# A change to a kernel

A Trainium2 kernel in Tile. Each change is traced through the code before it is run; then its result is given, and at the end why.

## The inputs

From the reference program:

~~~python
D_MODEL = 2048
BATCH = 1
SEQ = 256
DEPTH = 2
ATT_HEAD_DIM = 64
ATT_SLOTS = 8
DILATION_PAIRS = ((128, 1), (512, 4), (2048, 16))
N_DIL = len(DILATION_PAIRS)
ATT_HEADS = ATT_SLOTS * N_DIL
ATT_WIDTH = ATT_HEADS * ATT_HEAD_DIM
ATT_OUT = ATT_SLOTS * ATT_HEAD_DIM
SSD_HEAD_DIM = 64
SSD_INNER = D_MODEL // 2
SSD_HEADS = SSD_INNER // SSD_HEAD_DIM
SSD_GROUPS = 2
SSD_HPG = SSD_HEADS // SSD_GROUPS
SSD_STATE = 128
SSD_CONV = 5
SSD_CHUNK = 128
CONV_CH = SSD_INNER + 2 * SSD_GROUPS * SSD_STATE
POOL_WINDOWS = (2, 4, 8, 16)
POOL_GROUP = D_MODEL // 16
POOL_WIDTH = POOL_GROUP * len(POOL_WINDOWS)
MIX_WIDTH = ATT_OUT + SSD_INNER + POOL_WIDTH
IN_SIZES = (ATT_WIDTH, ATT_WIDTH, ATT_WIDTH, SSD_INNER, CONV_CH, 2 * SSD_HEADS, POOL_WIDTH)
IN_WIDTH = sum(IN_SIZES)
D_FF = -(-8 * D_MODEL // (3 * 256)) * 256
RMS_EPS = 1e-6
NEG_INF = -1e30
kernel_name = "hybrid_dilated_ssd_pool_encoder"
_drawn_inputs = setup_inputs
def setup_inputs(seed: int = 0) -> dict:
    key = jax.random.key(seed)
    ks = jax.random.split(key, 20)
    f32 = jnp.float32
    nrm = lambda k, shape, scale: jax.random.normal(k, shape, f32) * scale
    dt0 = jnp.exp(jax.random.uniform(ks[6], (DEPTH, 2, SSD_HEADS), f32) * (math.log(0.1) - math.log(0.001))
                  + math.log(0.001))
    return {
        "x": nrm(ks[0], (BATCH, SEQ, D_MODEL), 1.0),
        "norm1_w": 1.0 + nrm(ks[1], (DEPTH, D_MODEL), 0.02),
        "w_in": nrm(ks[2], (DEPTH, D_MODEL, IN_WIDTH), D_MODEL ** -0.5),
        "conv_w": nrm(ks[3], (DEPTH, SSD_CONV, CONV_CH), SSD_CONV ** -0.5),
        "conv_b": nrm(ks[4], (DEPTH, CONV_CH), 0.02),
        "dt_bias": dt0 + jnp.log(-jnp.expm1(-dt0)),
        "a_log": jnp.log(jax.random.uniform(ks[7], (DEPTH, 2, SSD_HEADS), f32, 1.0, 16.0)),
        "d_skip": 1.0 + nrm(ks[8], (DEPTH, SSD_HEADS), 0.02),
        "ssd_norm_w": 1.0 + nrm(ks[9], (DEPTH, SSD_INNER), 0.02),
        "pool_w": nrm(ks[10], (DEPTH, len(POOL_WINDOWS), POOL_GROUP, POOL_GROUP), POOL_GROUP ** -0.5),
        "pool_scale": 1.0 + nrm(ks[11], (DEPTH, POOL_WIDTH), 0.02),
        "w_out": nrm(ks[12], (DEPTH, MIX_WIDTH, D_MODEL), MIX_WIDTH ** -0.5),
        "norm2_w": 1.0 + nrm(ks[13], (DEPTH, D_MODEL), 0.02),
        "w_gate": nrm(ks[14], (DEPTH, D_MODEL, D_FF), D_MODEL ** -0.5),
        "w_up": nrm(ks[15], (DEPTH, D_MODEL, D_FF), D_MODEL ** -0.5),
        "w_down": nrm(ks[16], (DEPTH, D_FF, D_MODEL), D_FF ** -0.5),
        "final_norm_w": 1.0 + nrm(ks[17], (D_MODEL,), 0.02),
    }
def setup_inputs(seed=0):
    import zlib
    import numpy as np
    out = dict(_drawn_inputs(seed))
    spreads = {}
    factors = {'d_skip': 6.145,
     'ssd_norm_w': 3.456,
     'pool_scale': 5.417,
     'norm2_w': 3.356,
     'final_norm_w': 2.826}
    for name, (base, spread) in spreads.items():
        noise = np.random.default_rng([zlib.crc32(name.encode()), seed]).standard_normal(out[name].shape)
        drawn = base * np.exp(spread * noise) if base else spread * noise
        out[name] = __import__('jax').numpy.asarray(drawn.astype(out[name].dtype))
    for name, factor in factors.items():
        out[name] = (out[name] * factor).astype(out[name].dtype)
    return out
~~~

## The kernel

This version passes the check below. Parts that the changes do not touch are left out, as marked.

~~~python
from contextlib import ExitStack
import numpy as np
import concourse.bass as bass
import concourse.tile as tile
from concourse import mybir
F32 = mybir.dt.float32
F32R = mybir.dt.float32r
AF = mybir.ActivationFunctionType
ALU = mybir.AluOpType
L = 2
T = 256
KT = 16
D = 2048
DFF = 5632
PARTS = (4, 4, 3)
ATT = 1536
INNER = 1024
EPS = 1e-6
SLOT_D = [2.0 ** (-(s + 1) / 3.0) for s in range(8)]
GROUP_C = [2.0 ** (-8.0 * g / 3.0) for g in range(3)]
P_N1, P_N2, P_CW, P_CB, P_SN, P_PS, P_DT, P_NUM = 0, 16, 32, 92, 104, 112, 116, 118
C_U, C_ONE, C_LW, C_ID, C_QS, C_NUM = 0, 128, 256, 384, 512, 516
LEAD = 3
RAW_AHEAD = 2
HELD = 2
HEADS_AT = 6
CONV_ORDER = (8, 9, 10, 11, 0, 1, 2, 3, 4, 5, 6, 7)
MIX_ATT = (8, 9, 10, 14)
MIX_POOL = (15, 13, 12, 11)
def trunk(ctx, tc, xT, xin, wall, par, fin, dsk, plw, cst, dtab, rcnt, out):
    nc = tc.nc
    PE, ACT, DVE, POOL = nc.tensor, nc.scalar, nc.vector, nc.gpsimd
    const = ctx.enter_context(tc.tile_pool(name="const", bufs=1))
    xres = ctx.enter_context(tc.tile_pool(name="xres", bufs=2))
    rawp = ctx.enter_context(tc.tile_pool(name="rawp", bufs=3))
    hlp = ctx.enter_context(tc.tile_pool(name="hlp", bufs=LEAD + 2))
    s2 = ctx.enter_context(tc.tile_pool(name="s2", bufs=38))
    s1 = ctx.enter_context(tc.tile_pool(name="s1", bufs=10))
    pp = ctx.enter_context(tc.tile_pool(name="pp", bufs=4))
    ep = ctx.enter_context(tc.tile_pool(name="ep", bufs=8))
    sm = ctx.enter_context(tc.tile_pool(name="sm", bufs=2))
    accp = ctx.enter_context(tc.tile_pool(name="accp", bufs=4, space=bass.MemoryType.PSUM))
    auxp = ctx.enter_context(tc.tile_pool(name="auxp", bufs=4, space=bass.MemoryType.PSUM))
    drp = ctx.enter_context(tc.tile_pool(name="drp", bufs=2, space=bass.MemoryType.DRAM))
    ctx.enter_context(tc.manual_schedule())
    def t2(name, dt=F32):
        return s2.tile([128, 512], dt, tag="t2", name=name)
    def t1(name, dt=F32):
        return s1.tile([128, 256], dt, tag="t1", name=name)
    def t3(name, dt=F32):
        return ep.tile([128, 3, T], dt, tag="e", name=name)
    def bank(name):
        return auxp.tile([128, 512], F32, tag="aux", name=name)
    units = []
    off = 0
    def add(kind, l, j, n=KT, **kw):
        nonlocal off
        w = n * 128
        units.append(dict(kind=kind, l=l, j=j, n=n, w=w, src=wall[off:off + 128 * w].rearrange("(p w) -> p w", p=128), **kw))
        off += 128 * w
    def build_units():
        for l in range(L):
# ... lines 63 to 78 left out
            for n in range(HELD, 4):
                for q in range(4):
                    add("out", l, n, q=q, nq=4)
            f0 = 0
            for p, nf in enumerate(PARTS):
                for f in range(f0, f0 + nf):
                    for kind in ("gate", "up"):
                        for q in range(4):
                            add(kind, l, f, q=q, nq=4)
                for n in range(4):
                    for q in range(nf):
                        add("down", l, n, q=q, nq=nf, part=p, f0=f0)
                f0 += nf
    build_units()
    NU = len(units)
    raw = {}
    halves = {}
    def load(i):
        if i < NU:
            u = units[i]
            raw[i] = rawp.tile([128, 2048], F32, tag="raw", name="raw")[:, :u["w"]]
            if i == 0:
                for c in range(0, 2048, 512):
                    nc.sync.dma_start(raw[i][:, c:c + 512], u["src"][:, c:c + 512])
            else:
                nc.sync.dma_start(raw[i], u["src"])
    def prep(hx):
        i, h = divmod(hx, 2)
        if i >= NU:
            return
        n = units[i]["n"]
        s = slice(0, (n + 1) // 2 * 128) if h == 0 else slice((n + 1) // 2 * 128, n * 128)
        w = s.stop - s.start
        hi = hlp.tile([128, 1024], F32R, tag="hi", name="whi")[:, :w]
        lo = hlp.tile([128, 1024], F32R, tag="lo", name="wlo")[:, :w]
        q = 512 if i == 0 else 1024
        for c in range(0, w, q):
            e = min(c + q, w)
            r = raw[i][:, s.start + c:s.start + e]
            ACT.copy(hi[:, c:e], r)
            DVE.tensor_tensor(lo[:, c:e], r, hi[:, c:e].bitcast(F32), op=ALU.subtract)
        halves[hx] = (hi, lo)
    xs = [xres.tile([128, D], F32, tag="xs", name="xs") for _ in range(2)]
    xt = {}
    def x_load(k):
        for kk in range(k, k + 4, 2):
            t = t2("xt")
            nc.sync.dma_start(t.rearrange("p (a b) -> p a b", a=2), xT[:, kk:kk + 2])
            xt[kk], xt[kk + 1] = t[:, :T], t[:, T:]
    epst = const.tile([128, 1], F32, name="epst")
    DVE.memset(epst, EPS)
    warm = const.tile([128, 1], F32, name="warm")
    ACT.activation(warm, epst, AF.Square)
    pr = const.tile([128, L, P_NUM], F32, name="pr")
    nc.sync.dma_start(pr, par)
    for i in range(RAW_AHEAD):
        x_load(4 * i)
        load(i)
    cs = const.tile([128, C_NUM], F32, name="cs")
    ds = const.tile([128, L, 16], F32, name="ds")
    dtb = const.tile([128, 2, 512], F32, name="dtb")
    def const_load(n):
        if n == 0:
            nc.sync.dma_start(cs, cst)
        elif n == 12:
            for c in range(2):
                nc.sync.dma_start(xs[c], xin[c])
        elif n == 4:
            nc.gpsimd.dma_start(ds, dsk.partition_broadcast(128))
            nc.sync.dma_start(dtb, dtab)
    triU = cs[:, C_U:C_U + 128]
    triL = cs[:, C_LW:C_LW + 128]
    ones = cs[:, C_ONE:C_ONE + 128]
    ident = cs[:, C_ID:C_ID + 128]
    st = {}
    def xpair(k, l, off, v=None):
        if k == 0:
            st["xp"] = [None] * KT
        t = t2("xp", F32R)
        v = xt[k] if v is None else v
        w = pr[:, l, off + k:off + k + 1]
        ACT.activation(t[:, :T], v, AF.Copy, scale=w)
        DVE.scalar_tensor_tensor(t[:, T:], v, w, t[:, :T].bitcast(F32), op0=ALU.mult, op1=ALU.subtract)
        st["xp"][k] = t
    def residual(n, accs):
        for c in range(2):
            x = xs[c][:, n * 512:n * 512 + 512]
            DVE.tensor_tensor(x, x, accs[c], op=ALU.add)
    def squares(n):
        if n == 0:
            st["ssq"] = sm.tile([128, 8], F32, name="ssq", bufs=1)
        for c in range(2):
            q = t2("sq")
            ACT.activation(q, xs[c][:, n * 512:n * 512 + 512], AF.Square, accum_out=st["ssq"][:, c * 4 + n:c * 4 + n + 1])
    def xtrans_feat(n, l, off, half):
        p = bank("xf")
        for b in range(2):
            f = (4 * n + 2 * half + b) * 128
            for c in range(2):
                PE.transpose(p[:, b * T + c * 128:b * T + c * 128 + 128], xs[c][:, f:f + 128], ident)
                yield
        for b in range(2):
            xpair(4 * n + 2 * half + b, l, off, p[:, b * T:b * T + T])
    def rstd_cols():
        r = sm.tile([128, T + 4], F32, name="rbc", bufs=1)
        q = r[:, T:T + 2]
        DVE.tensor_reduce(q, st["ssq"].rearrange("p (c n) -> p c n", c=2), axis=mybir.AxisListType.X, op=ALU.add)
        ACT.activation(q, q, AF.Sqrt, scale=1.0 / D, bias=epst)
        DVE.reciprocal(q, q)
        st["r"] = r
    def rstd_rows():
        r = st["r"]
        p = bank("rr")
        for c in range(2):
            PE.matmul(p[:, c * 128:c * 128 + 128], lhsT=r[:, T + c:T + c + 1].to_broadcast([128, 128]), rhs=ident,
                      start=True, stop=True)
            yield
        ACT.copy(r[:, :T], p[:, :T])
    def rstd_parity():
        r = st["r"]
        p = bank("rp")
        for c in range(2):
            PE.matmul(p[:, c:c + 1], lhsT=r[:, c:T:2], rhs=ident[:, :1], start=True, stop=True)
            yield
        DVE.tensor_copy(r[:, T + 2:T + 4], p[:, :2])
    def sqacc(k):
        if k == 0:
            st["sa"] = t1("sa")
            ACT.activation(st["sa"], xt[0], AF.Square)
        else:
            q = t1("sq")
            ACT.activation(q, xt[k], AF.Square)
            (DVE if k == KT - 1 else POOL).tensor_tensor(st["sa"], st["sa"], q, op=ALU.add)
    def stats_pe():
        p = bank("ss")
        sa = st["sa"]
        PE.matmul(p[:, :T], lhsT=ones, rhs=sa, start=True, stop=True)
        for c in range(2):
            PE.matmul(p[:, T + c:T + c + 1], lhsT=sa[:, c * 128:(c + 1) * 128], rhs=ones[:, :1],
                      start=True, stop=True)
            PE.matmul(p[:, T + 2 + c:T + 3 + c], lhsT=sa[:, c::2], rhs=ones[:, :1], start=True, stop=True)
        r = sm.tile([128, T + 4], F32, name="rbc", bufs=1)
        ACT.activation(r, p[:, :T + 4], AF.Sqrt, scale=1.0 / D, bias=epst)
        DVE.reciprocal(r, r)
        st["r"] = r
    def comb(acc, name="cd"):
        c = t1("cc")
        ACT.copy(c, acc[:, T:])
        d = t1(name)
        DVE.tensor_tensor(d, acc[:, :T], c, op=ALU.add)
        return d
    def weights(i, k):
        nh = (units[i]["n"] + 1) // 2
        hi, lo = halves[2 * i + k // nh]
        c = slice((k % nh) * 128, (k % nh) * 128 + 128)
        return hi[:, c], lo[:, c]
    def mm_tile(acc, w, rhs, first, last):
        hi, lo = w
        if not last:
            PE.matmul(acc, lhsT=hi, rhs=rhs, start=first, stop=False)
            side_slot()
        PE.matmul(acc[:, T:], lhsT=lo, rhs=rhs[:, :T], start=False, stop=False)
        side_slot()
        if last:
            PE.matmul(acc, lhsT=hi, rhs=rhs, start=False, stop=True)
    def mm_feature(i, operand, n, mid):
        acc = accp.tile([128, 512], F32, tag="acc", name="acc")
        for k in range(n):
            mid(k)
            mm_tile(acc, weights(i, k), operand(k), k == 0, k == n - 1)
        del halves[2 * i], halves[2 * i + 1]
        return acc
    def mm_token(i, operand, parity, mid):
# ... lines 252 to 254 left out
        if q == 0:
            st["tacc", key] = [accp.tile([128, 512], F32, tag="acc", name="acc") for _ in range(2)]
# ... lines 257 to 278 left out
    def at(step, fn, *a, pos=6):
        sched.setdefault(step, []).append((pos, fn, a))
    active = []
    def run_side(step, k):
        todo = [t for t in sched.get(step, []) if t[0] == k]
        if todo:
            sched[step] = [t for t in sched[step] if t[0] != k]
            if not sched[step]:
                del sched[step]
        for _, fn, a in todo:
            g = fn(*a)
            if g is not None:
                active.append(g)
    def side_slot():
        if active:
            try:
                next(active[0])
            except StopIteration:
                active.pop(0)
                side_slot()
    def side_flush():
        while active:
            side_slot()
    def dt_evac(l, acc):
        S = st["ssd"]
# ... lines 304 to 313 left out
        S.update(xv=x, w=w, u=u, ln=ln, ev=e, da=da)
    def dt_exp(l):
        S = st["ssd"]
        w = S["w"]
        ACT.activation(w[:32], w[:32], AF.Exp)
        ea = sm.tile([128, 1], F32, name="ea")
        ACT.activation(ea[:32], pr[:32, l, P_DT + 1:P_DT + 2], AF.Exp)
        S["ea"] = ea
    def dt_ln():
        S = st["ssd"]
        u, ln = S["u"], S["ln"]
        DVE.tensor_scalar(u[:32], S["w"][:32], 1.0, None, op0=ALU.add)
        ACT.activation(ln[:32], u[:32], AF.Ln)
    def dt_fin():
        S = st["ssd"]
        x, w, u, ea, ln, e, da = (S.pop(n) for n in ("xv", "w", "u", "ea", "ln", "ev", "da"))
        DVE.tensor_scalar(e[:32], u[:32], -1.0, None, op0=ALU.add)
        DVE.tensor_tensor(e[:32], w[:32], e[:32], op=ALU.subtract)
        DVE.reciprocal(u[:32], u[:32])
        DVE.tensor_tensor(e[:32], e[:32], u[:32], op=ALU.mult)
        DVE.tensor_tensor(e[:32], e[:32], ln[:32], op=ALU.add)
        dt = w
        DVE.scalar_tensor_tensor(dt[:32], x[:32], 0.0, e[:32], op0=ALU.max, op1=ALU.add)
        DVE.tensor_scalar(da[:32], dt[:32], ea[:32], -1.0, op0=ALU.mult, op1=ALU.mult)
        S["dt"], S["da"] = dt, da
    def dt_cols():
        S = st["ssd"]
        p = bank("dtp")
        for n, src in enumerate((S["dt"], S["da"])):
            for c in range(2):
                o = (2 * n + c) * 32
                PE.transpose(p[:, o:o + 32], src[:32, c * 128:(c + 1) * 128], ident[:32, :32])
                yield
        dc = sm.tile([128, 4, 32], F32, name="dcol")
        DVE.tensor_copy(dc, p[:, :128].rearrange("p (a b) -> p a b", a=4))
        S["dcol"] = dc
        del S["dt"], S["da"]
    def cumsums():
        S = st["ssd"]
# ... lines 353 to 371 left out
        ac = sm.tile([128, 2, 32], F32, name="acol")
        DVE.tensor_copy(ac, p[:, :64].rearrange("p (a b) -> p a b", a=2))
        nb = sm.tile([128, 32], F32, name="nbias")
# ... lines 375 to 378 left out
        dr = drp.tile([16, 512], F32, name="rowd")
        nc.gpsimd.dma_start(dr, rows[:16])
        S.update(ac=ac, nb=nb, dr=dr)
    def conv(l, j, acc):
        S = st["ssd"]
        d = comb(acc)
        pad = pp.tile([128, 272], F32, tag="pad", name="pad")
        POOL.memset(pad[:, 0:2], 0.0)
        POOL.memset(pad[:, T + 2:T + 4], 0.0)
        POOL.tensor_tensor(pad[:, 2:T + 2], d, st["r"][:, :T], op=ALU.mult)
        S["pad", j] = pad
    def conv_tap0(l, j):
        S = st["ssd"]
        a = t1("cv")
        w = P_CW + 5 * j
        ACT.activation(a, S["pad", j][:, 0:T], AF.Copy, scale=pr[:, l, w:w + 1])
        S["cv", j] = a
    def conv_taps(l, j):
        S = st["ssd"]
        pad, a = S.pop(("pad", j)), S["cv", j]
        w = P_CW + 5 * j
        for m in range(1, 5):
            DVE.scalar_tensor_tensor(a, pad[:, m:m + T], pr[:, l, w + m:w + m + 1], a, op0=ALU.mult, op1=ALU.add)
    def conv_silu(l, j):
        S = st["ssd"]
        if j < 8:
            o = t1("xf")
            S["xf", j] = o
        else:
            g = (j - 8) % 2
            if j < 10:
                S["bc", g] = t2("bc")
            o = S["bc", g][:, (j - 8) // 2 * T:(j - 8) // 2 * T + T]
        ACT.activation(o, S.pop(("cv", j)), AF.Silu, bias=pr[:, l, P_CB + j:P_CB + j + 1])
    def cb(g):
        S = st["ssd"]
# ... lines 415 to 426 left out
    def xtrans(j):
        S = st["ssd"]
        xf = S.pop(("xf", j))
# ... lines 430 to 440 left out
    def row_load(h):
        S = st["ssd"]
        t = t2("rowb")
        nc.gpsimd.dma_start(t, S["dr"][h].partition_broadcast(128))
        S["row", h] = t
    def decay(h):
        S = st["ssd"]
        row = S.pop(("row", h))
        e = t3("e").rearrange("p a (c b) -> p (a c) b", c=2)
        ac = S["ac"]
        f, b = h, 16 + h
        POOL.tensor_scalar(e[:, 0], row[:, 0:128], ac[:, 0, f:f + 1], 0.0, op0=ALU.subtract, op1=ALU.min)
        POOL.tensor_scalar(e[:, 2], row[:, 128:256], ac[:, 1, f:f + 1], 0.0, op0=ALU.subtract, op1=ALU.min)
        POOL.tensor_scalar(e[:, 3], row[:, 256:384], ac[:, 0, b:b + 1], 0.0, op0=ALU.subtract, op1=ALU.min)
        POOL.tensor_scalar(e[:, 5], row[:, 384:512], ac[:, 1, b:b + 1], 0.0, op0=ALU.subtract, op1=ALU.min)
        S["e", h] = (e, row)
    def decay_exp(h):
        S = st["ssd"]
        e, row = S["e", h]
        nb = S["nb"]
        f, b = h, 16 + h
        ACT.activation(e[:, 1], row[:, 128:256], AF.Exp, bias=nb[:, f:f + 1])
        ACT.activation(e[:, 4], row[:, 256:384], AF.Exp, bias=nb[:, b:b + 1])
        for o in (0, 3):
            v = e[:, o:o + 3:2]
            ACT.activation(v, v, AF.Exp)
        S["e", h] = e
    def gmat(h):
        S = st["ssd"]
# ... lines 470 to 473 left out
        def stt(o, s, msk):
            DVE.scalar_tensor_tensor(o, o, s, msk, op0=ALU.mult, op1=ALU.mult)
# ... lines 476 to 481 left out
    def ymm(h):
        S = st["ssd"]
# ... lines 484 to 495 left out
    def z_evac(g, accs):
        S = st["ssd"]
        for c in range(2):
            z = t2("zs")
            ACT.activation(z, accs[c], AF.Silu, scale=st["r"][:, T + c:T + c + 1])
            S["z", c, g] = z
    def gate_skip(l, g):
        S = st["ssd"]
        for c in range(2):
            x = S["x", c, g].rearrange("p (h e) -> p h e", h=8)
            POOL.tensor_tensor(x, x, ds[:, l, g * 8:g * 8 + 8].to_broadcast([128, 8, 64]), op=ALU.mult)
    def gate_mul(g):
        S = st["ssd"]
        ss = S["ss", g] = sm.tile([128, 2], F32, name="yss")
        for c in range(2):
            x, z = S.pop(("x", c, g)), S["z", c, g]
            DVE.tensor_tensor(x, S["y", g][c], x, op=ALU.add)
            DVE.tensor_tensor(z, z, x, op=ALU.mult)
            ACT.activation(x, z, AF.Square, accum_out=ss[:, c:c + 1])
        S.pop(("y", g))
    def gate_norm(g):
        S = st["ssd"]
        q = sm.tile([128, 2], F32, name="ysq")
        ACT.activation(q, S.pop(("ss", g)), AF.Sqrt, scale=1.0 / 512, bias=epst)
        rr = sm.tile([128, 2], F32, name="yr")
        DVE.reciprocal(rr, q)
        for c in range(2):
            z = S["z", c, g]
            DVE.tensor_scalar(z, z, rr[:, c:c + 1], None, op0=ALU.mult)
    def gate2(l, g, half):
        S = st["ssd"]
        p = bank("yt")
        for b in range(2):
            o = (2 * half + b) * 128
            for c in range(2):
                PE.transpose(p[:, b * T + c * 128:b * T + c * 128 + 128], S["z", c, g][:, o:o + 128], ident)
                yield
        for b in range(2):
            kt = g * 4 + 2 * half + b
            t = t2("mix", F32R)
            w = pr[:, l, P_SN + kt:P_SN + kt + 1]
            v = p[:, b * T:(b + 1) * T]
            ACT.activation(t[:, :T], v, AF.Copy, scale=w)
            DVE.scalar_tensor_tensor(t[:, T:], v, w, t[:, :T].bitcast(F32), op0=ALU.mult, op1=ALU.subtract)
            st["mix"][kt] = t
        if half == 1:
            for c in range(2):
                del S["z", c, g]
    def v_evac(g, accs):
        for c in range(2):
            t = t2("v")
            col = T + c if g == 0 else T + 2 + c
            ACT.activation(t, accs[c], AF.Copy, scale=st["r"][:, col:col + 1])
            st["v", g, c] = t
    def qk_evac(pair, m, acc):
        if m % 3 == 0:
            st["qk", pair, m // 3] = t3("qk")
        d = comb(acc)
        o = st["qk", pair, m // 3][:, m % 3]
        if m < 3:
            DVE.scalar_tensor_tensor(o, d, cs[:, C_QS + pair:C_QS + pair + 1], st["r"][:, :T],
                                     op0=ALU.mult, op1=ALU.mult)
        else:
            DVE.tensor_tensor(o, d, st["r"][:, :T], op=ALU.mult)
    def att_a(pair, c):
        q, k = st["qk", pair, 0], st["qk", pair, 1]
        p = [bank("sc") for _ in range(2)]
        for o, n, m in ((0, T, 0), (T, 128, 1), (T + 128, 128, 2)):
            for sl in range(2):
                a = slice(64 * sl, 64 * sl + 64)
                PE.matmul(p[sl][:, o:o + n], lhsT=q[a, m, c::2], rhs=k[a, m] if m == 0 else k[a, m, c::2],
                          start=True, stop=True)
        if c == 1:
            del st["qk", pair, 0], st["qk", pair, 1]
        for sl in range(2):
            s = t2("s")
            mx = sm.tile([128, 4], F32, tag="mx", name="mx", bufs=6)
            DVE.tensor_tensor_reduce(s, p[sl], dtb[:, c], scale=SLOT_D[2 * pair + sl], scalar=-3e38, op0=ALU.add,
                                     op1=ALU.max, accum_out=mx[:, 0:1])
            DVE.tensor_scalar(mx[:, 1:2], mx[:, 0:1], -1.0, None, op0=ALU.mult)
            ACT.activation(s, s, AF.Exp, bias=mx[:, 1:2], accum_out=mx[:, 2:3])
            st["p", pair, sl, c] = (s, mx)
    def att_n(pair, c):
        for sl in range(2):
            s, mx = st["p", pair, sl, c]
            DVE.reciprocal(mx[:, 3:4], mx[:, 2:3])
            DVE.tensor_scalar(s, s, mx[:, 3:4], None, op0=ALU.mult)
            st["p", pair, sl, c] = s
    def att_b(pair, sl, c):
        s = st["p", pair, sl, c]
        p = bank("pt")
        for b in range(4):
            PE.transpose(p[:, b * 128:b * 128 + 128], s[:, b * 128:b * 128 + 128], ident)
            yield
        t = t2("pts")
        ACT.copy(t, p)
        st["p", pair, sl, c] = t
    def att_c(pair, c):
        if c == 0:
            st["op", pair] = bank("op")
        p = st["op", pair]
        pt = [st.pop(("p", pair, sl, c)) for sl in range(2)]
        vs = (st["v", 0, 0], st["v", 0, 1], st["v", 1, c], st["v", 2, c])
        for b in range(4):
            for sl in range(2):
                h = (2 * pair + sl) * 64
                PE.matmul(p[64 * sl:64 * sl + 64, c * 128:c * 128 + 128], lhsT=vs[b][:, h:h + 64],
                          rhs=pt[sl][:, b * 128:b * 128 + 128], start=(b == 0), stop=(b == 3))
        del pt
        if c == 0:
            return
        del st["op", pair]
        t = t2("mix", F32R)
        pv = p[:, :T].rearrange("p (c j) -> p j c", c=2)
        hv = t[:, :T].rearrange("p (j c) -> p j c", c=2)
        lv = t[:, T:].rearrange("p (j c) -> p j c", c=2)
        ACT.copy(hv, pv)
        DVE.tensor_tensor(lv, pv, hv.bitcast(F32), op=ALU.subtract)
        st["mix"][MIX_ATT[pair]] = t
        if pair == 3:
            for g in range(3):
                for c in range(2):
                    del st["v", g, c]
    def pool_load(l):
        t = t2("plw")
        nc.gpsimd.dma_start(t, plw[l])
        st["plw"] = t
        st["rc"] = [t2("rc") for _ in range(2)]
        for n in range(2):
            nc.gpsimd.dma_start(st["rc"][n], rcnt[n].partition_broadcast(128))
    def pool_evac(g, acc):
        d = comb(acc)
        up = pp.tile([128, 272], F32, tag="pad", name="pad")
        POOL.memset(up[:, 0:8], 0.0)
        POOL.memset(up[:, T + 8:T + 16], 0.0)
        DVE.tensor_tensor(up[:, 8:T + 8], d, st["r"][:, :T], op=ALU.mult)
        a = up
        lo, hi = 0, 272
        for m in range(g + 1):
            b = pp.tile([128, 272], F32, tag="pad2", name="pad2", bufs=2)
            sh = (1, 0) if m == 0 else (1 << (m - 1), 1 << (m - 1))
            lo, hi = lo + sh[0], hi - sh[1]
            POOL.tensor_tensor(b[:, lo:hi], a[:, lo - sh[0]:hi - sh[0]], a[:, lo + sh[1]:hi + sh[1]], op=ALU.add)
            a = b
        m = t1("pm")
        POOL.tensor_tensor(m, a[:, 8:T + 8], st["rc"][g // 2][:, (g % 2) * T:(g % 2) * T + T], op=ALU.mult)
        POOL.tensor_tensor(m, m, up[:, 8:T + 8], op=ALU.subtract)
        st["pm", g] = m
    def pool_mm(l, g):
        m = st.pop(("pm", g))
        p = bank("pl")
        PE.matmul(p[:, :T], lhsT=st["plw"][:, g * 128:g * 128 + 128], rhs=m, start=True, stop=True)
        yield
        t = t2("mix", F32R)
        w = pr[:, l, P_PS + g:P_PS + g + 1]
        ACT.activation(t[:, :T], p[:, :T], AF.Copy, scale=w)
        DVE.scalar_tensor_tensor(t[:, T:], p[:, :T], w, t[:, :T].bitcast(F32), op0=ALU.mult, op1=ALU.subtract)
        st["mix"][MIX_POOL[g]] = t
        if g == 0:
            del st["plw"], st["rc"]
    def ff_up(f, accs):
        st["fv"] = []
        for c in range(2):
            v = t2("fv")
            DVE.scalar_tensor_tensor(v, accs[c], st["r"][:, T + c:T + c + 1], st["sg"][c], op0=ALU.mult, op1=ALU.mult)
            st["fv"].append(v)
        del st["sg"]
    def ff_trans(f, half, fv):
        p = bank("ft")
        for b in range(2):
            o = (2 * half + b) * 128
            for c in range(2):
                PE.transpose(p[:, b * T + c * 128:b * T + c * 128 + 128], fv[c][:, o:o + 128], ident)
                yield
        for b in range(2):
            t = t2("ffp", F32R)
            v = p[:, b * T:b * T + T]
            ACT.copy(t[:, :T], v)
            DVE.tensor_tensor(t[:, T:], v, t[:, :T].bitcast(F32), op=ALU.subtract)
            st["ff", 4 * f + 2 * half + b] = t
    def fin_load():
        st["fw"] = [t2("fw") for _ in range(4)]
        for n in range(4):
            nc.gpsimd.dma_start(st["fw"][n], fin[n * 512:n * 512 + 512].partition_broadcast(128))
    def fin_weight(n):
        for c in range(2):
            x = xs[c][:, n * 512:n * 512 + 512]
            POOL.tensor_tensor(x, x, st["fw"][n], op=ALU.mult)
    def final():
        q = sm.tile([128, 2], F32, name="fsq")
        DVE.tensor_reduce(q, st["ssq"].rearrange("p (c n) -> p c n", c=2), axis=mybir.AxisListType.X, op=ALU.add)
        ACT.activation(q, q, AF.Sqrt, scale=1.0 / D, bias=epst)
        r = sm.tile([128, 2], F32, name="fr")
        DVE.reciprocal(r, q)
        for c in range(2):
            x = xs[c][:, 1536:]
            DVE.scalar_tensor_tensor(x, x, r[:, c:c + 1], st["fw"][3], op0=ALU.mult, op1=ALU.mult)
            (nc.sync if c == 0 else nc.scalar).dma_start(out[c][:, 1536:], x)
        for c, a, b, on_act in ((0, 0, 512, True), (1, 0, 512, False), (0, 512, 1024, True), (1, 512, 1536, False),
                                (0, 1024, 1536, True)):
            x = xs[c][:, a:b]
            if on_act:
                ACT.activation(x, x, AF.Copy, scale=r[:, c:c + 1])
            else:
                DVE.tensor_scalar(x, x, r[:, c:c + 1], None, op0=ALU.mult)
            nc.sync.dma_start(out[c][:, a:b], x)
    def evac(i, acc):
        u = units[i]
        kind, l, j = u["kind"], u["l"], u["j"]
        if kind == "dt":
# ... lines 706 to 710 left out
            at(i + 7, cumsums)
            st["mix"] = [None] * 16
        elif kind == "xbc":
            conv(l, j, acc)
# ... lines 715 to 722 left out
            if j == HEADS_AT:
                b = i + 2
                for h in range(16):
                    at(b + h - (0 if h == 0 else 1), row_load, h, pos="a")
                    at(b + h + 1, decay, h, pos="a")
                    at(b + h + 1, decay_exp, h, pos="b")
# ... lines 729 to 737 left out
        elif kind == "z":
            if j == 3:
                st["ssd"] = {}
            if j % 4 == 3:
                if i == 3:
                    at(i + 2, z_evac, 0, acc, pos="c")
                else:
                    z_evac(j // 4, acc)
        elif kind == "v":
            if j % 4 == 3:
                v_evac(j // 4, acc)
        elif kind == "qk":
            pair, m = divmod(j, 6)
            qk_evac(pair, m, acc)
            if m == 5:
                b = i + 3 if pair == 0 else i + 2
                for c in range(2):
                    at(b + c, att_a, pair, c, pos=13)
                    at(b + c + 1, att_n, pair, c, pos="a")
                    for sl in range(2):
                        at(b + c + 1, att_b, pair, sl, c, pos=5)
                    at(b + c + 2, att_c, pair, c, pos=2)
        elif kind == "u":
            if j == 3:
                pass
            pool_evac(j, acc)
            at(i + 2, pool_mm, l, j, pos=11)
        elif kind == "out":
            residual(j, acc)
            squares(j)
            at(i + 2, xtrans_feat, j, l, P_N2, 0, pos=2)
            at(i + 2, xtrans_feat, j, l, P_N2, 1, pos=10)
            if j == 3:
                at(i + 3, rstd_cols, pos="b")
        elif kind == "gate":
            st["sg"] = []
            for c in range(2):
                s = t2("sg")
                ACT.activation(s, acc[c], AF.Silu, scale=st["r"][:, T + c:T + c + 1])
                st["sg"].append(s)
        elif kind == "up":
            ff_up(j, acc)
            fv = st.pop("fv")
            at(i + 2, ff_trans, j, 0, fv, pos=2)
            at(i + 2, ff_trans, j, 1, fv, pos=10)
        elif kind == "down":
            residual(j, acc)
            if u["part"] == len(PARTS) - 1:
                squares(j)
                if l + 1 < L:
                    at(i + 2, xtrans_feat, j, l + 1, P_N1, 0, pos=2)
                    at(i + 2, xtrans_feat, j, l + 1, P_N1, 1, pos=10)
                    if j == 3:
                        at(i + 3, rstd_cols, pos="b")
                        at(i + 4, rstd_rows, pos=2)
                        at(i + 5, rstd_parity, pos=2)
                else:
                    if j == 0:
                        ACT.activation(warm, epst, AF.Sqrt)
                        fin_load()
                    if j < 3:
                        fin_weight(j)
            if j == 3:
                for f in range(4 * u["f0"], 4 * (u["f0"] + u["nq"])):
                    del st["ff", f]
    for k in range(4):
        xpair(k, 0, P_N1)
    prep(0)
    prep(1)
    prev = None
    for i, u in enumerate(units):
        kind, l, j = u["kind"], u["l"], u["j"]
# ... lines 810 to 814 left out
        if i < 3:
            for k in range(4 * i + 4, 4 * i + 8):
                xpair(k, 0, P_N1)
        for h in (2 * i + 2, 2 * i + 3, 2 * i + 4):
            if 2 <= h < 8 and h == 2 * i + 4 or h > 8 and h == 2 * i + 2:
                continue
            prep(h)
        run_side(i, "b")
        if i < 4:
            for k in range(4 * i, 4 * i + 4):
                sqacc(k)
        if prev is not None:
            evac(i - 1, prev)
        run_side(i, "c")
        run_side(i, "d")
        if kind == "qk" and j == 12:
            pool_load(l)
        mid = lambda k, step=i: run_side(step, k)
        if kind in ("z", "v", "out", "gate", "up", "down"):
            if kind == "out":
                operand = lambda k: st["mix"][k]
            elif kind == "down":
                operand = lambda k, f0=u["f0"]: st["ff", 4 * f0 + k]
            else:
                operand = lambda k: st["xp"][k]
            prev = mm_token(i, operand, kind == "v" and j >= 4, mid)
        else:
            prev = mm_feature(i, lambda k: st["xp"][k], u["n"], mid)
        side_flush()
        assert i not in sched, (i, sched[i])
        if l == 0 and kind == "z" and j == 4:
            stats_pe()
            xt.clear()
    evac(NU - 1, prev)
    final()
def _constants():
    p = np.arange(128)
    c = np.zeros((128, C_NUM), np.float32)
    c[:, C_U:C_U + 128] = p[:, None] <= p[None, :]
    c[:, C_ONE:C_ONE + 128] = 1.0
    c[:, C_LW:C_LW + 128] = p[:, None] >= p[None, :]
    c[:, C_ID:C_ID + 128] = np.eye(128)
    for j in range(4):
        c[:64, C_QS + j] = 0.125 / SLOT_D[2 * j]
        c[64:, C_QS + j] = 0.125 / SLOT_D[2 * j + 1]
    d = np.full((128, 2, 512), -1e30, np.float64)
    for k in range(2):
        t = 2 * p + k
        s = np.arange(T)
        r = np.abs(t[:, None] - s[None, :])
        d[:, k, :T] = np.where(r <= 64, -r * GROUP_C[0], -1e30)
        r = np.abs(t[:, None] - t[None, :])
        d[:, k, T:T + 128] = np.where(r % 4 == 0, -r * GROUP_C[1], -1e30)
        d[:, k, T + 128:] = np.where(r % 16 == 0, -r * GROUP_C[2], -1e30)
    s = np.arange(T)
    n = [np.minimum(s + w // 2, T) - np.maximum(s - w // 2, 0) for w in (2, 4, 8, 16)]
    rc = (1.0 / np.stack(n)).astype(np.float32).reshape(2, 512)
    return c, d.astype(np.float32), rc
def _feature(w):
    k, n = w.shape[0] // 128, w.shape[1] // 128
    return w.reshape(k, 128, n, 128).transpose(2, 1, 0, 3).reshape(n, 128, k * 128)
def _token(w):
    q, n = w.shape[0] // 512, w.shape[1] // 512
    return w.reshape(q, 4, 128, n, 512).transpose(3, 0, 2, 1, 4).reshape(n, q, 128, 2048)
def _pack(inp):
    out = []
    put = lambda a: out.append(np.ascontiguousarray(a).reshape(-1))
    for l in range(L):
        w = inp["w_in"][l]
        q, k, v, z, xbc, dt, u = np.split(w, np.cumsum([ATT, ATT, ATT, INNER, 1536, 32])[:6], axis=1)
        put(_token(z))
        dtp = np.zeros((D, 128), np.float32)
        dtp[:, :32] = dt
        put(_feature(dtp))
        put(_feature(xbc)[list(CONV_ORDER)])
        put(_token(v))
        qf, kf = _feature(q), _feature(k)
        for p in range(4):
            put(qf[[p, 4 + p, 8 + p]])
            put(kf[[p, 4 + p, 8 + p]])
        put(_feature(u)[::-1])
        rows = [None] * KT
        for n in range(8):
            rows[n] = 4 + n
        for n in range(4):
            rows[MIX_ATT[n]] = n
            rows[MIX_POOL[n]] = 12 + n
        o = _token(inp["w_out"][l].reshape(KT, 128, D)[rows].reshape(D, D))
        for n in range(HELD):
            put(o[n][:3])
        for n in range(HELD):
            put(o[n][3])
        put(o[HELD:])
        g, up = _token(inp["w_gate"][l]), _token(inp["w_up"][l])
        gu = np.stack([g, up], axis=1)
        f0 = 0
        for n in PARTS:
            put(gu[f0:f0 + n])
            put(_token(inp["w_down"][l][f0 * 512:(f0 + n) * 512]))
            f0 += n
    return np.concatenate(out)
def kernel(**inputs):
    import concourse.bacc as bacc
    from concourse.bass_utils import run_bass_kernel_spmd
    inp = {k: np.ascontiguousarray(v) for k, v in inputs.items()}
    wall = _pack(inp)
    par = np.zeros((128, L, P_NUM), np.float32)
    for l in range(L):
        def cols(a):
            return a.reshape(-1, 128).T
        par[:, l, P_N1:P_N1 + 16] = cols(inp["norm1_w"][l])
        par[:, l, P_N2:P_N2 + 16] = cols(inp["norm2_w"][l])
        par[:, l, P_CW:P_CW + 60] = inp["conv_w"][l].reshape(5, 12, 128).transpose(2, 1, 0).reshape(128, 60)
        par[:, l, P_CB:P_CB + 12] = cols(inp["conv_b"][l])
        par[:, l, P_SN:P_SN + 8] = cols(inp["ssd_norm_w"][l])
        par[:, l, P_PS:P_PS + 4] = cols(inp["pool_scale"][l])
        par[:32, l, P_DT] = inp["dt_bias"][l].reshape(32)
        par[:32, l, P_DT + 1] = inp["a_log"][l].reshape(32)
    cst, dtab, rcnt = _constants()
    arrays = dict(
        xT=np.ascontiguousarray(inp["x"][0].reshape(T, KT, 128).transpose(2, 1, 0)),
        xin=inp["x"][0].reshape(2, 128, D), wall=wall, par=par,
        fin=inp["final_norm_w"],
        dsk=inp["d_skip"],
        plw=np.ascontiguousarray(inp["pool_w"].transpose(0, 2, 1, 3).reshape(L, 128, 512)),
        cst=cst, dtab=dtab, rcnt=rcnt,
    )
    nc = bacc.Bacc("TRN2", target_bir_lowering=False, num_devices=1)
    aps = [nc.dram_tensor(n, a.shape, mybir.dt.from_np(a.dtype), kind="ExternalInput").ap() for n, a in arrays.items()]
    aps.append(nc.dram_tensor("out", (2, 128, D), F32, kind="ExternalOutput").ap())
    with tile.TileContext(nc) as tc, ExitStack() as ctx:
        trunk(ctx, tc, *aps)
    r = run_bass_kernel_spmd(nc, [arrays], core_ids=[0])
    return np.ascontiguousarray(r.results[0]["out"].reshape(1, T, D))
~~~

## The check

Each version is built for the chip and then run in the instruction-level simulator with its race detector on. The run must end, and the outputs must be finite and agree with the reference within bounds. A version can fail by a data race, a semaphore race, a deadlock, NaN or inf, wrong values, a read of memory that it has not written, or a refusal by the build. The simulator fills memory that was never written with NaN and refuses most reads of bytes that still belong to an earlier tile. Tile gives a tile its slot at its first write; tiles of one tag take their slots in the order in which the code first writes them, while other ready work may be reordered; a deadlock over slots is found when the kernel is built.

## Change 1, to the kernel above

~~~diff
--- before.py
+++ after.py
@@ -160,6 +160,15 @@
         ACT.activation(t[:, :T], v, AF.Copy, scale=w)
         DVE.scalar_tensor_tensor(t[:, T:], v, w, t[:, :T].bitcast(F32), op0=ALU.mult, op1=ALU.subtract)
         st["xp"][k] = t
+    def move(v, d):
+        for a in range(4):
+            for b in range(4):
+                nc.sync.dma_start(d[32 * b:32 * b + 32, 128 * a:128 * a + 128],
+                                  v[32 * a:32 * a + 32, 128 * b:128 * b + 128])
+    def turned(d, m):
+        return d.rearrange("p (a m j) -> p m a j", a=4, m=4)[:, m]
+    def cols(t):
+        return t.rearrange("p (a j) -> p a j", a=4)
     def residual(n, accs):
         for c in range(2):
             x = xs[c][:, n * 512:n * 512 + 512]
@@ -170,15 +179,29 @@
         for c in range(2):
             q = t2("sq")
             ACT.activation(q, xs[c][:, n * 512:n * 512 + 512], AF.Square, accum_out=st["ssq"][:, c * 4 + n:c * 4 + n + 1])
-    def xtrans_feat(n, l, off, half):
-        p = bank("xf")
-        for b in range(2):
-            f = (4 * n + 2 * half + b) * 128
+    def x_turn(n):
+        st["xv", n] = [t2("xv") for _ in range(2)]
+        for c in range(2):
+            DVE.transpose(st["xv", n][c], xs[c][:, n * 512:n * 512 + 512])
+    def x_move(n):
+        st["xd", n] = [t2("xd") for _ in range(2)]
+        for v, d in zip(st.pop(("xv", n)), st["xd", n]):
+            move(v, d)
+    def x_split(n, l, off, half):
+        if n == 0 and half == 0:
+            st["xp"] = [None] * KT
+        for m in (2 * half, 2 * half + 1):
+            k = 4 * n + m
+            t = t2("xp", F32R)
+            w = pr[:, l, off + k:off + k + 1]
             for c in range(2):
-                PE.transpose(p[:, b * T + c * 128:b * T + c * 128 + 128], xs[c][:, f:f + 128], ident)
-                yield
-        for b in range(2):
-            xpair(4 * n + 2 * half + b, l, off, p[:, b * T:b * T + T])
+                v = turned(st["xd", n][c], m)
+                hi, lo = (cols(t[:, o + c * 128:o + c * 128 + 128]) for o in (0, T))
+                ACT.activation(hi, v, AF.Copy, scale=w)
+                DVE.scalar_tensor_tensor(lo, v, w, hi.bitcast(F32), op0=ALU.mult, op1=ALU.subtract)
+            st["xp"][k] = t
+        if half:
+            del st["xd", n]
     def rstd_cols():
         r = sm.tile([128, T + 4], F32, name="rbc", bufs=1)
         q = r[:, T:T + 2]
@@ -560,11 +583,11 @@
     def att_a(pair, c):
         q, k = st["qk", pair, 0], st["qk", pair, 1]
         p = [bank("sc") for _ in range(2)]
-        for o, n, m in ((0, T, 0), (T, 128, 1), (T + 128, 128, 2)):
+        for o, n, m in ((0, 2, 0), (2, 1, 1), (3, 1, 2)):
             for sl in range(2):
                 a = slice(64 * sl, 64 * sl + 64)
-                PE.matmul(p[sl][:, o:o + n], lhsT=q[a, m, c::2], rhs=k[a, m] if m == 0 else k[a, m, c::2],
-                          start=True, stop=True)
+                PE.matmul(p[sl].rearrange("p (b m i) -> p m b i", b=4, m=4)[:, o:o + n], lhsT=q[a, m, c::2],
+                          rhs=k[a, m] if m == 0 else k[a, m, c::2], start=True, stop=True)
         if c == 1:
             del st["qk", pair, 0], st["qk", pair, 1]
         for sl in range(2):
@@ -579,17 +602,15 @@
         for sl in range(2):
             s, mx = st["p", pair, sl, c]
             DVE.reciprocal(mx[:, 3:4], mx[:, 2:3])
+            v = t2("pv")
             DVE.tensor_scalar(s, s, mx[:, 3:4], None, op0=ALU.mult)
-            st["p", pair, sl, c] = s
-    def att_b(pair, sl, c):
-        s = st["p", pair, sl, c]
-        p = bank("pt")
-        for b in range(4):
-            PE.transpose(p[:, b * 128:b * 128 + 128], s[:, b * 128:b * 128 + 128], ident)
-            yield
-        t = t2("pts")
-        ACT.copy(t, p)
-        st["p", pair, sl, c] = t
+            DVE.transpose(v, s)
+            st["p", pair, sl, c] = v
+    def att_b(pair, c):
+        for sl in range(2):
+            d = t2("pts")
+            move(st["p", pair, sl, c], d)
+            st["p", pair, sl, c] = d
     def att_c(pair, c):
         if c == 0:
             st["op", pair] = bank("op")
@@ -600,7 +621,7 @@
             for sl in range(2):
                 h = (2 * pair + sl) * 64
                 PE.matmul(p[64 * sl:64 * sl + 64, c * 128:c * 128 + 128], lhsT=vs[b][:, h:h + 64],
-                          rhs=pt[sl][:, b * 128:b * 128 + 128], start=(b == 0), stop=(b == 3))
+                          rhs=turned(pt[sl], b), start=(b == 0), stop=(b == 3))
         del pt
         if c == 0:
             return
@@ -658,21 +679,25 @@
         for c in range(2):
             v = t2("fv")
             DVE.scalar_tensor_tensor(v, accs[c], st["r"][:, T + c:T + c + 1], st["sg"][c], op0=ALU.mult, op1=ALU.mult)
-            st["fv"].append(v)
+            t = t2("ft")
+            DVE.transpose(t, v)
+            st["fv"].append(t)
         del st["sg"]
-    def ff_trans(f, half, fv):
-        p = bank("ft")
-        for b in range(2):
-            o = (2 * half + b) * 128
+    def ff_move(f):
+        st["fd"] = [t2("fd") for _ in range(2)]
+        for v, d in zip(st.pop("fv"), st["fd"]):
+            move(v, d)
+    def ff_split(f, half):
+        for m in (2 * half, 2 * half + 1):
+            t = t2("ffp", F32R)
             for c in range(2):
-                PE.transpose(p[:, b * T + c * 128:b * T + c * 128 + 128], fv[c][:, o:o + 128], ident)
-                yield
-        for b in range(2):
-            t = t2("ffp", F32R)
-            v = p[:, b * T:b * T + T]
-            ACT.copy(t[:, :T], v)
-            DVE.tensor_tensor(t[:, T:], v, t[:, :T].bitcast(F32), op=ALU.subtract)
-            st["ff", 4 * f + 2 * half + b] = t
+                v = turned(st["fd"][c], m)
+                hi, lo = (cols(t[:, o + c * 128:o + c * 128 + 128]) for o in (0, T))
+                ACT.copy(hi, v)
+                DVE.tensor_tensor(lo, v, hi.bitcast(F32), op=ALU.subtract)
+            st["ff", 4 * f + m] = t
+        if half:
+            del st["fd"]
     def fin_load():
         st["fw"] = [t2("fw") for _ in range(4)]
         for n in range(4):
@@ -754,9 +779,8 @@
                 for c in range(2):
                     at(b + c, att_a, pair, c, pos=13)
                     at(b + c + 1, att_n, pair, c, pos="a")
-                    for sl in range(2):
-                        at(b + c + 1, att_b, pair, sl, c, pos=5)
-                    at(b + c + 2, att_c, pair, c, pos=2)
+                    at(b + c + 2, att_b, pair, c, pos="a")
+                    at(b + c + 2, att_c, pair, c, pos=10)
         elif kind == "u":
             if j == 3:
                 pass
@@ -765,8 +789,10 @@
         elif kind == "out":
             residual(j, acc)
             squares(j)
-            at(i + 2, xtrans_feat, j, l, P_N2, 0, pos=2)
-            at(i + 2, xtrans_feat, j, l, P_N2, 1, pos=10)
+            x_turn(j)
+            at(i + 2, x_move, j, pos="a")
+            at(i + 2, x_split, j, l, P_N2, 0, pos=2)
+            at(i + 2, x_split, j, l, P_N2, 1, pos=8)
             if j == 3:
                 at(i + 3, rstd_cols, pos="b")
         elif kind == "gate":
@@ -777,16 +803,18 @@
                 st["sg"].append(s)
         elif kind == "up":
             ff_up(j, acc)
-            fv = st.pop("fv")
-            at(i + 2, ff_trans, j, 0, fv, pos=2)
-            at(i + 2, ff_trans, j, 1, fv, pos=10)
+            at(i + 2, ff_move, j, pos="a")
+            at(i + 2, ff_split, j, 0, pos=2)
+            at(i + 2, ff_split, j, 1, pos=8)
         elif kind == "down":
             residual(j, acc)
             if u["part"] == len(PARTS) - 1:
                 squares(j)
                 if l + 1 < L:
-                    at(i + 2, xtrans_feat, j, l + 1, P_N1, 0, pos=2)
-                    at(i + 2, xtrans_feat, j, l + 1, P_N1, 1, pos=10)
+                    x_turn(j)
+                    at(i + 2, x_move, j, pos="a")
+                    at(i + 2, x_split, j, l + 1, P_N1, 0, pos=2)
+                    at(i + 2, x_split, j, l + 1, P_N1, 1, pos=8)
                     if j == 3:
                         at(i + 3, rstd_cols, pos="b")
                         at(i + 4, rstd_rows, pos=2)
@@ -869,7 +897,11 @@
     s = np.arange(T)
     n = [np.minimum(s + w // 2, T) - np.maximum(s - w // 2, 0) for w in (2, 4, 8, 16)]
     rc = (1.0 / np.stack(n)).astype(np.float32).reshape(2, 512)
+    d = d.reshape(128, 2, 4, 4, 32).transpose(0, 1, 3, 2, 4).reshape(128, 2, 512)
     return c, d.astype(np.float32), rc
+def _order(n):
+    f = np.arange(n).reshape(n // 512, 4, 4, 32)
+    return f.transpose(0, 2, 1, 3).reshape(n)
 def _feature(w):
     k, n = w.shape[0] // 128, w.shape[1] // 128
     return w.reshape(k, 128, n, 128).transpose(2, 1, 0, 3).reshape(n, 128, k * 128)
@@ -880,7 +912,7 @@
     out = []
     put = lambda a: out.append(np.ascontiguousarray(a).reshape(-1))
     for l in range(L):
-        w = inp["w_in"][l]
+        w = inp["w_in"][l][_order(D)]
         q, k, v, z, xbc, dt, u = np.split(w, np.cumsum([ATT, ATT, ATT, INNER, 1536, 32])[:6], axis=1)
         put(_token(z))
         dtp = np.zeros((D, 128), np.float32)
@@ -905,12 +937,12 @@
         for n in range(HELD):
             put(o[n][3])
         put(o[HELD:])
-        g, up = _token(inp["w_gate"][l]), _token(inp["w_up"][l])
+        g, up = _token(inp["w_gate"][l][_order(D)]), _token(inp["w_up"][l][_order(D)])
         gu = np.stack([g, up], axis=1)
         f0 = 0
         for n in PARTS:
             put(gu[f0:f0 + n])
-            put(_token(inp["w_down"][l][f0 * 512:(f0 + n) * 512]))
+            put(_token(inp["w_down"][l][f0 * 512:(f0 + n) * 512][_order(n * 512)]))
             f0 += n
     return np.concatenate(out)
 def kernel(**inputs):
@@ -922,8 +954,8 @@
     for l in range(L):
         def cols(a):
             return a.reshape(-1, 128).T
-        par[:, l, P_N1:P_N1 + 16] = cols(inp["norm1_w"][l])
-        par[:, l, P_N2:P_N2 + 16] = cols(inp["norm2_w"][l])
+        par[:, l, P_N1:P_N1 + 16] = cols(inp["norm1_w"][l][_order(D)])
+        par[:, l, P_N2:P_N2 + 16] = cols(inp["norm2_w"][l][_order(D)])
         par[:, l, P_CW:P_CW + 60] = inp["conv_w"][l].reshape(5, 12, 128).transpose(2, 1, 0).reshape(128, 60)
         par[:, l, P_CB:P_CB + 12] = cols(inp["conv_b"][l])
         par[:, l, P_SN:P_SN + 8] = cols(inp["ssd_norm_w"][l])
@@ -932,7 +964,7 @@
         par[:32, l, P_DT + 1] = inp["a_log"][l].reshape(32)
     cst, dtab, rcnt = _constants()
     arrays = dict(
-        xT=np.ascontiguousarray(inp["x"][0].reshape(T, KT, 128).transpose(2, 1, 0)),
+        xT=np.ascontiguousarray(inp["x"][0][:, _order(D)].reshape(T, KT, 128).transpose(2, 1, 0)),
         xin=inp["x"][0].reshape(2, 128, D), wall=wall, par=par,
         fin=inp["final_norm_w"],
         dsk=inp["d_skip"],
~~~

### Trace

1. The hunks, in order.
 - `move`, `turned`, `cols`: 16 SP DMAs of [32,128] blocks per tile, and two views.
 - `xtrans_feat` becomes `x_turn`, `x_move`, `x_split`: PE transposes and the "xf" bank go, and t2 tiles "xv" and "xd" come in.
 - `att_a`: the score output is a permuted view of the "sc" bank.
 - `att_n`/`att_b`: PE transposes, the "pt" bank and the ACT copy go. A t2 tile "pv" and DMAs into "pts" replace them.
 - `att_c`: `rhs=turned(pt[sl], b)`.
 - `ff_up`/`ff_trans`: new t2 tiles "ft" and "fd".
 - `evac`: new steps and positions; `att_c` moves from pos 2 to pos 10.
 - Host side: `dtab` columns, `_order` on weight rows, norms and `xT`.
 - `s2` keeps `bufs=38`.

2. Does the double permutation give the right feature? The Trainium skill's VectorE page states that the DVE transpose turns independent 32×32 blocks. So v[32a+i, 128b+32m+j] = x[32a+j, 128b+32m+i], and `move` puts that at d[32b+i, 128a+32m+j]. `turned(d, m)` then reads, on partition 32b+i, tokens 32a+j in natural order, of feature 128b+32m+i. `_order` maps position 128m+32b+i of each 512 to 128b+32m+i. First trip (a=b=m=0) and last (a=b=m=3, feature 480+i at position 480+i) agree, and a middle one does too: b=1, m=2 gives feature 192+i at position 288+i. `w_in`, `xT`, both norms, gate, up and each part of `w_down` take the same order. `xin` and `fin` stay natural, as `xs` does. This holds.

3. Attention order. The view `"p (b m i) -> p m b i"` writes logical key column 128m+32b+i at 128b+32m+i. The reshape and transpose of `d` in `_constants` do the same, so scores and `dtab` match. After transpose and move, `turned(pt[sl], m)` has key 128m+32b+i on partition 32b+i, which is the natural order of `vs[m]`. Element counts are 256, 128 and 128 in both the output view and `rhs`. Each of the three matmuls into a bank has `start=True`, but nothing accumulates across them, so clearing bits over the bank loses nothing. Values come out right.

4. Names and reads. `st["fv"]` is set in `evac` at step i+1 and popped by `ff_move` at i+2 "a"; `ff_split` runs at positions 2 and 8 of that step. The last quarter of the following "down" reads `st["ff", ...]` at step i+4 (i+3 for the part of three), later than the split. `x_split` resets `st["xp"]` at n=0, while "out" reads `mix` and "down" reads `ff`. All 16 blocks of `move` together cover the whole [128,512] tile, so no byte of "xd", "fd" or "pts" is unwritten. DMA legality: SBUF to SBUF, partition in dim 0 only, same dtype. No fault here.

5. t2 slots in the feed-forward part. At f=3 of the first part: 16 xp + 12 ff + 2 sg + at most 2 fv + 2 ft = 34; later 16 + 12 + 2 ft + 2 fd + the new ff tiles, still at most 36. "out" adds 2 xv and 2 xd beside 16 mix and a growing xp; mix tiles end as the last "out" units read them. Nothing tight shows there.

6. t2 slots in attention: how many are already held? Take pair 1, whose last qk unit is Q (j=11).
 - `xp`: 16, read by every qk and u unit.
 - `v`: 6, deleted only at pair 3.
 - `plw` and two `rc`: 3, from `pool_load` at step Q+1 (j == 12), read until the u units.
 - pair 0's mix: 1. Its `att_c` for c=1 ran at Q0+3+1+2 = Q0+6 = Q.
 - the SSD mix tiles from `gate2`: 8, if finished.
 The scheduling of `gate2` is in left-out lines of `evac`. The printed `row_load`/`decay` run ends about 18 steps after the xbc unit of `HEADS_AT`; 13 more steps precede qk, so the heads end near qk j=4 and the gates a few steps later. So 8 is the likely count, and the sum is 34.

7. The earlier code against 38. s for c=0 came at Q+2 pos 13. PE transposes ended s before "pts" was written, so two slots sufficed. s for c=1 at Q+3 pos 13 gave 34+2+2 = 38. `att_c` c=0 at Q+4 pos 2 then freed two. For pairs 2 and 3 the sums pass 38, but the waiting s writes needed only PE's `att_c` c=0, whose "pts" were already written. A wait, never a cycle.

8. The changed code on pair 1, slot by slot.
 - Q+2 pos 13: s(c0) ×2, total 36.
 - Q+3 "a", `att_n` c0: `DVE.transpose(v, s)` takes one pv at a time, 37 at peak, and returns to 36 as each s ends.
 - Q+3 pos 13: s(c1) ×2, total 38.
 - Q+4 "a": `att_b` c0 was registered before `att_n` c1, so `d = t2("pts")` is the next first write. It needs slot 39.
 Who could free one? pv(c0) ends only after `move` into that very "pts". s(c1) ends only after `att_n` c1 writes its pv, a t2 tile whose first write comes after "pts" in tag order. xp, v, plw, rc and the mix tiles have readers only in later steps. PE at Q+4 stops at pos 10, at `att_c` c0, which needs "pts". The wait closes on itself.

9. Does the finding hang on the unseen 8? With pair 2 the base is one higher (second attention mix), 35: s(c0) 37, pv transient 38, back to 37, s(c1) sl0 38, and s(c1) sl1 has no slot. pv(c0) cannot leave, since "pts" stands behind that s in order. So pair 2 blocks even with the base lower by two, because then "pts" is the 39th. If the SSD groups were not yet through `gate2`, their z and x tiles would hold t2 slots instead (z is `t2("zs")`), so the count would hardly fall. For pair 3 the base is 36 and pv itself is the 39th, though u's last reads of xp might help there.

10. Other hazards of the new DMAs: Tile orders the moves after the DVE transpose and before the reads of d, and plain copies between SBUF tiles use no xbar. No race is visible.

11. Weighing. The arithmetic of the permutations is right, and operands look legal; what the builder makes of a matmul whose output view has more dims than its moving operand is not settled by the printed lines. The leading fault is the t2 pool: `bufs=38` fitted a two-slot life per score half, and the source and destination of `move` now overlap while the other half's s is held. The expected result is a cycle over t2 slots during the attention of pair 1 or 2, found when the kernel is built. The remaining doubt is the unseen schedule of `gate2`.

Verdict before the run: it deadlocks (chance of passing: 19 in 100).

### Result

The version deadlocked.

~~~text
DeadlockException: Deadlock detected!
Tile pts_3134 (needed by I-3135, InstDMACopy from kernel.py::166) is waiting for a slot of tag 't2' of pool 's2' (bufs=38); all of that tag's slots are held by mix_2248, mix_2251, mix_2325, mix_2328, mix_2803, mix_2806, mix_2905, mix_2908, mix_2922, plw_2952, pv_3061, pv_3065, rc_2954, rc_2955, s_3116, s_3121, v_1610, v_1612, v_1837, v_1839, v_2063, v_2065, xp_118, xp_121, xp_124, xp_127, xp_149, xp_152, xp_155, xp_158, xp_212, xp_215, xp_218, xp_221, xp_270, xp_273, xp_276, xp_279.
If the tiles on a line above must be live at the same time, raise bufs= for their tag or give some of them another tag.
  line 977, in kernel: with tile.TileContext(nc) as tc, ExitStack() as ctx:
~~~

## Trying a fix

Step 8 found this: pts_3134 is the 39th claim on t2's 38 slots, with pv_3061/pv_3065 and s_3116/s_3121 held. The 9 mix tiles confirm the base of 34. The repair needs no second t2 tile per half: stage pv in ep, move back into s.

~~~diff
--- before.py
+++ after.py
@@ -603,13 +603,13 @@
             s, mx = st["p", pair, sl, c]
             DVE.reciprocal(mx[:, 3:4], mx[:, 2:3])
-            v = t2("pv")
+            v = t3("pv")[:, :2].rearrange("p a b -> p (a b)")
             DVE.tensor_scalar(s, s, mx[:, 3:4], None, op0=ALU.mult)
             DVE.transpose(v, s)
-            st["p", pair, sl, c] = v
+            st["p", pair, sl, c] = (s, v)
     def att_b(pair, c):
         for sl in range(2):
-            d = t2("pts")
-            move(st["p", pair, sl, c], d)
-            st["p", pair, sl, c] = d
+            s, v = st["p", pair, sl, c]
+            move(v, s)
+            st["p", pair, sl, c] = s
     def att_c(pair, c):
         if c == 0:
~~~

Each half now holds two t2 slots from att_a to att_c, and neither att_n nor att_b claims one. Pairs 2 and 3 may still wait at s for c=1, but att_c for c=0 can run without that s. Tag e has 8 slots; about three qk and four pv tiles fit. The 16 blocks overwrite all of s after the transpose has read it. Residual risks are left-out schedule lines and a second fault in the views or the new DMAs. Chance of passing: 77 in 100.

The patched version passed the check.

The run confirms that the slot cycle is gone and that the permuted views and block moves give right values; the patched version was not run on a chip. The patch cures the fault and adds no needless order, since `move` back into `s` needs the finished transpose anyway. It gives up two to four slots of tag `e`, shared with `qk`.

## Why change 1 failed

The deciding rule is the check's: tiles of one tag are first written in code order, so a tag that is full at a tile's first write must hold a tile that can end without that tile or a later one of the tag. Before the change the PSUM bank "pt" stood between the two `t2` tiles: the PE transposes ended `s` before `ACT.copy(t, p)` first wrote "pts".

On a chip. The build stops while the instructions are being ordered, so no program exists and nothing reaches a chip.

The trace in hindsight. The forecast was right, and step 8 decided it. Step 6 could give 8 SSD mix tiles only as the likely count, since the `evac` lines that schedule `gate2` are left out; the holder list bears it out, and that settles the `gate2` doubt of steps 9 and 11.
Step 9 is false in "even with the base lower by two, because then "pts" is the 39th". Base 33 plus two `pv` and two `s` is 37, so the first `pts` is the 38th and fits, and its `move` frees a `pv` for the second. One lower, 34, gives the 39th.
The stop left the permutations of steps 2 and 3 and the `att_a` output view open. The patched version keeps them and passes, so the build takes the view and the values agree.

To carry over. When an in-place or PSUM-staged step becomes a copy between two tiles of one shared tag, count every live tile at the destination's first write, including the next half's tiles already written, and check that some holder can leave without a later tile of that tag.
